# A change to a kernel

A Trainium2 kernel in Tile for eight cores. Each change is traced through the code before it is run; then its result is given, and at the end why.

## The reference

~~~python
import math
import jax, jax.numpy as jnp
from jax import lax
import numpy as np
D_MODEL = 2048
BATCH = 1
SEQ = 256
DEPTH = 1
N_META = 16
MIX_WIDTH = D_MODEL
POOL_WIDTH = MIX_WIDTH // 2
CONV_WIDTH = MIX_WIDTH - POOL_WIDTH
POOL_WINDOWS = (2, 4, 8, 16)
N_POOL_GROUPS = len(POOL_WINDOWS)
POOL_GROUP_DIM = POOL_WIDTH // N_POOL_GROUPS
CONV_HEADS = 8
CONV_KSIZE = 31
IN_WIDTH = POOL_WIDTH + 2 * CONV_WIDTH
PEER_HEADS = 8
PEER_NKEYS = 128
PEER_EXPERTS = PEER_NKEYS * PEER_NKEYS
PEER_QDIM = 256
PEER_HALF = PEER_QDIM // 2
PEER_TOPK = 16
PEER_ROWS = 16
RMS_EPS = 1e-6
LN_EPS = 1e-5
kernel_name = "hymba_pool_conformer_peer_block"
def rms_norm(x, g):
    xf = x.astype(jnp.float32)
    y = xf * lax.rsqrt(jnp.mean(xf * xf, axis=-1, keepdims=True) + RMS_EPS)
    return (y * g.astype(jnp.float32)).astype(x.dtype)
def layer_norm(x, g, b):
    xf = x.astype(jnp.float32)
    mu = jnp.mean(xf, axis=-1, keepdims=True)
    xc = xf - mu
    var = jnp.mean(xc * xc, axis=-1, keepdims=True)
    y = xc * lax.rsqrt(var + LN_EPS) * g.astype(jnp.float32) + b.astype(jnp.float32)
    return y.astype(x.dtype)
def causal_multiscale_pool(xp):
    T = xp.shape[1]
    xf = xp.astype(jnp.float32)
    c0 = jnp.concatenate([jnp.zeros_like(xf[:, :1]), jnp.cumsum(xf, axis=1)], axis=1)
    t = jnp.arange(T, dtype=jnp.int32)
    win = jnp.array(POOL_WINDOWS, dtype=jnp.int32)
    lo = jnp.maximum(t[:, None] + 1 - win[None, :], 0)
    g_idx = jnp.arange(N_POOL_GROUPS, dtype=jnp.int32)[None, :]
    window_sum = c0[:, 1:] - c0[:, lo, g_idx]
    count = (t[:, None] + 1 - lo).astype(jnp.float32)
    mean = window_sum / count[None, :, :, None]
    return (mean - xf).astype(xp.dtype)
def causal_depthwise_conv(x, w, b):
    C = x.shape[-1]
    K = w.shape[0]
    y = lax.conv_general_dilated(
        x, w[:, None, :], window_strides=(1,), padding=[(K - 1, 0)],
        dimension_numbers=("NWC", "WIO", "NWC"), feature_group_count=C)
    return y + b
def peer_ffn(xn, wq, keys, down, up):
    B, T, D = xn.shape
    q = (xn @ wq).reshape(B, T, PEER_HEADS, 2, PEER_HALF)
    s = jnp.einsum("bthpd,hpnd->bthpn", q, keys).astype(jnp.float32)
    sv, si = lax.top_k(s, PEER_TOPK)
    cand_score = (sv[..., 0, :, None] + sv[..., 1, None, :]).reshape(B, T, PEER_HEADS, PEER_TOPK * PEER_TOPK)
    cand_idx = (si[..., 0, :, None] * PEER_NKEYS + si[..., 1, None, :]).reshape(B, T, PEER_HEADS, PEER_TOPK * PEER_TOPK)
    top_score, pos = lax.top_k(cand_score, PEER_TOPK)
    expert_idx = jnp.take_along_axis(cand_idx, pos, axis=-1)
    gate = jax.nn.softmax(top_score, axis=-1).astype(xn.dtype)
    R = B * T
    nb = R // PEER_ROWS
    def block(args):
        xb, ib, gb = args
        u = jnp.take(down, ib, axis=0)
        hidden = jnp.einsum("rd,rhkd->rhk", xb, u)
        act = gb * jax.nn.gelu(hidden, approximate=False)
        v = jnp.take(up, ib, axis=0)
        return jnp.einsum("rhk,rhkd->rd", act, v)
    out = lax.map(block, (xn.reshape(nb, PEER_ROWS, D),
                          expert_idx.reshape(nb, PEER_ROWS, PEER_HEADS, PEER_TOPK),
                          gate.reshape(nb, PEER_ROWS, PEER_HEADS, PEER_TOPK)))
    return out.reshape(B, T, D)
def setup_float32(seed: int = 0) -> dict:
    key = jax.random.key(0)
    ks = jax.random.split(key, 20)
    f32 = jnp.float32
    D, L = D_MODEL, DEPTH
    def nrm(k, shape, scale):
        return jax.random.normal(k, shape, f32) * scale
    return {
        "x": nrm(ks[0], (BATCH, SEQ, D), 1.0),
        "meta_tokens": nrm(ks[1], (N_META, D), 1.0),
        "mix_norm_g": 1.0 + nrm(ks[2], (L, D), 0.02),
        "w_in": nrm(ks[3], (L, D, IN_WIDTH), D ** -0.5),
        "pool_w": nrm(ks[4], (L, N_POOL_GROUPS, POOL_GROUP_DIM, POOL_GROUP_DIM), POOL_GROUP_DIM ** -0.5),
        "pool_scale": 1.0 + nrm(ks[5], (L, POOL_WIDTH), 0.02),
        "conv_dw_w": nrm(ks[6], (L, CONV_KSIZE, CONV_WIDTH), CONV_KSIZE ** -0.5),
        "conv_dw_b": nrm(ks[7], (L, CONV_WIDTH), 0.02),
        "conv_ln_g": 1.0 + nrm(ks[8], (L, CONV_WIDTH), 0.02),
        "conv_ln_b": nrm(ks[9], (L, CONV_WIDTH), 0.02),
        "conv_pw_w": nrm(ks[10], (L, CONV_WIDTH, CONV_WIDTH), CONV_WIDTH ** -0.5),
        "conv_pw_b": nrm(ks[11], (L, CONV_WIDTH), 0.02),
        "w_out": nrm(ks[12], (L, MIX_WIDTH, D), MIX_WIDTH ** -0.5),
        "ffn_norm_g": 1.0 + nrm(ks[13], (L, D), 0.02),
        "peer_wq": nrm(ks[14], (L, D, PEER_HEADS * PEER_QDIM), D ** -0.5),
        "peer_keys": nrm(ks[15], (L, PEER_HEADS, 2, PEER_NKEYS, PEER_HALF), PEER_HALF ** -0.5),
        "peer_down": nrm(ks[16], (L, PEER_EXPERTS, D), D ** -0.5),
        "peer_up": nrm(ks[17], (L, PEER_EXPERTS, D), 0.5),
        "final_norm_g": 1.0 + nrm(ks[18], (D,), 0.02),
    }
def reference_float32(x, meta_tokens, mix_norm_g, w_in, pool_w, pool_scale, conv_dw_w, conv_dw_b,
              conv_ln_g, conv_ln_b, conv_pw_w, conv_pw_b, w_out, ffn_norm_g, peer_wq,
              peer_keys, peer_down, peer_up, final_norm_g):
    B = x.shape[0]
    meta = jnp.broadcast_to(meta_tokens[None].astype(x.dtype), (B, N_META, D_MODEL))
    h = jnp.concatenate([meta, x], axis=1)
    T = h.shape[1]
    for l in range(DEPTH):
        hn = rms_norm(h, mix_norm_g[l])
        proj = hn @ w_in[l]
        xp = proj[..., :POOL_WIDTH]
        xa = proj[..., POOL_WIDTH:POOL_WIDTH + CONV_WIDTH]
        xg = proj[..., POOL_WIDTH + CONV_WIDTH:]
        pooled = causal_multiscale_pool(xp.reshape(B, T, N_POOL_GROUPS, POOL_GROUP_DIM))
        ya = jnp.einsum("btgc,gcd->btgd", pooled, pool_w[l]).reshape(B, T, POOL_WIDTH) * pool_scale[l]
        glu = xa * jax.nn.sigmoid(xg)
        cv = causal_depthwise_conv(glu, conv_dw_w[l], conv_dw_b[l])
        cv = jax.nn.silu(layer_norm(cv, conv_ln_g[l], conv_ln_b[l]))
        yb = cv @ conv_pw_w[l] + conv_pw_b[l]
        h = h + jnp.concatenate([ya, yb], axis=-1) @ w_out[l]
        h = h + peer_ffn(rms_norm(h, ffn_norm_g[l]), peer_wq[l], peer_keys[l], peer_down[l], peer_up[l])
    h = rms_norm(h, final_norm_g)
    return h[:, N_META:]
_drawn_inputs = setup_float32
def setup_float32(seed=0):
    import zlib
    import numpy as np
    out = dict(_drawn_inputs(seed))
    spreads = {}
    factors = {}
    for name, (base, spread) in spreads.items():
        noise = np.random.default_rng([zlib.crc32(name.encode()), seed]).standard_normal(out[name].shape)
        drawn = base * np.exp(spread * noise) if base else spread * noise
        out[name] = __import__('jax').numpy.asarray(drawn.astype(out[name].dtype))
    for name, factor in factors.items():
        out[name] = (out[name] * factor).astype(out[name].dtype)
    return out
def setup_inputs():
    return {k: jnp.asarray(v).astype(jnp.bfloat16) for k, v in setup_float32(0).items()}
def reference(**inputs):
    out = reference_float32(**{k: v.astype(jnp.float32) for k, v in inputs.items()})
    return jax.tree.map(lambda v: v.astype(jnp.bfloat16), out)
~~~

## The kernel

This version passes the check below. Parts that the changes do not touch are left out, as marked.

~~~python
from contextlib import ExitStack
from concourse import mybir
import concourse.bass as bass
BF = mybir.dt.bfloat16
F32 = mybir.dt.float32
U32 = mybir.dt.uint32
ALU = mybir.AluOpType
AF = mybir.ActivationFunctionType
AX = mybir.AxisListType
X8 = ("core_a", "core_b", "hbm")
RG = [list(range(8))]
P = 128
D = 2048
T = 256
NM = 16
TT = T + NM
RMS_EPS = 1e-6
LN_EPS = 1e-5
NEG = -3.0e38
DEPTH = 3
RING = 6
WQ_AT = (8, 9, 10, 11)
def input_shard_spec():
    return {
        "conv_dw_w": (None, None, X8),
        "conv_dw_b": (None, X8),
        "pool_scale": (None, X8),
        "conv_pw_w": (None, None, X8),
        "conv_pw_b": (None, X8),
        "w_out": (None, None, X8),
        "ffn_norm_g": (None, X8),
        "final_norm_g": (X8,),
        "peer_wq": (None, None, X8),
        "peer_keys": (None, X8, None, None, None),
        "peer_down": (None, X8, None),
        "peer_up": (None, X8, None),
    }
def kernel(tc, ins, outs):
# ... lines 39 to 43 left out
    SYNC = mybir.DependencyInfo(mybir.DependencyClass.Sync, mybir.DependencyReason.DATA)
    chain = []
    class Ordered:
        def __init__(self, eng):
            self.eng = eng
        def __getattr__(self, op):
            f = getattr(self.eng, op)
            def call(*args, **kw):
                return tc.keep_in_program_order(f(*args, **kw))
            return call
    pe, dve, act_, pool, sp = (Ordered(e) for e in (nc.tensor, nc.vector, nc.scalar, nc.gpsimd, nc.sync))
    act_.preload_act_table(AF.Silu)
    def load(dst, src, paced=True):
        i = sp.dma_start(out=dst, in_=src)
        if paced:
            if len(chain) >= DEPTH:
                tc.add_manual_dep(i.ins, chain[-DEPTH].ins.name, SYNC, reason="pace loads")
            chain.append(i)
        return i
    with tc.sbuf_pool(name="persist", bufs=1) as pp:
        def T1(shape, dt, name):
            return pp.tile(shape, dt, name=name)
# ... lines 66 to 74 left out
        dT = T1([P, 8, 2048], F32, "dT")
        dTv = dT[:].rearrange("p k e -> p (k e)").bitcast(BF).rearrange("p (k e two) -> p k e two", k=8, two=2)
        gel = [T1([P, 2048], BF, f"gel{a}") for a in range(2)]
        act = [T1([P, 16, P], BF, f"act{a}") for a in range(2)]
        wq = T1([P, 16, 256], BF, "wq")
        keysT = T1([P, 2, P], F32, "keysT")
        h2t = T1([P, 2, 256], F32, "h2t")
        gfin = T1([P, 256], F32, "gfin")
        rs3 = T1([P, 2], F32, "rs3")
        ident = T1([P, P], BF, "ident")
        identf = T1([P, P], F32, "identf")
        onesf = T1([P, P], F32, "onesf")
        onesb = T1([P, 1], BF, "onesb")
# ... lines 88 to 90 left out
        def rsqrt(ap, n):
            pool.tensor_tensor(ap, ap, mhalf[:, 0:n], ALU.pow)
        with tc.collective(replica_groups=RG, sems=16,
                           shared_outs=[t[:] for t in f1 + b1 + f3 + bk]) as cc, ExitStack() as ctx:
            sems = list(cc.sems)
            sent = {}
            def gather(dst, src, k):
                sent[k] = dst, cc.remote_dma_broadcast_einops(dst, src, remote_sem=sems[k], repeat="R p f -> S p R f")
            def scatter(dst, src, k):
                sent[k] = dst, cc.remote_dma_broadcast_einops(dst, src, remote_sem=sems[k],
                                                              rearrange="R p S f -> S p R f")
            def arrive(k):
                dst, n = sent[k]
                cc.wait_inc(sems[k], n, acquire=[dst])
            ptp = ctx.enter_context(tc.psum_pool(name="ptp", bufs=2))
            with tc.psum_pool(name="pfl", bufs=2) as pfl, tc.psum_pool(name="pmm", bufs=4) as pmm:
                ring = []
                wqsrc = ins["peer_wq"][0].rearrange("(r p two) c -> p r (two c)", p=P, two=2)
                dnt = pp.tile([P, RING, 512], F32, name="dnt")
                evac = [0]
                late_loads = []
                def next_piece():
                    n = len(ring)
                    if n == 32:
                        return
                    if n in WQ_AT:
                        q = WQ_AT.index(n)
                        load(wq[:, 4 * q:4 * q + 4].rearrange("p (r two) c -> p r (two c)", two=2),
                             wqsrc[:, 2 * q:2 * q + 2])
                    i, b = n // 2, n % 2
                    load(dnt[:, n % RING, :].bitcast(BF), ins["peer_down"][0, i * P:(i + 1) * P, b * 1024:(b + 1) * 1024])
                    ring.append(n)
                def fill(cnt, engines="DA", defer=False):
                    todo = []
                    for _ in range(cnt):
                        n = evac[0]
                        if n == 32:
                            break
                        evac[0] += 1
                        i, b = n // 2, n % 2
                        t = pfl.tile([P, 512], F32, name="tf")
                        for k in range(4):
                            pe.transpose(t[:, k * P:(k + 1) * P], dnt[:, n % RING, k * P:(k + 1) * P], identf[:])
                        todo.append((t[:].rearrange("p (k e) -> p k e", k=4),
                                     dT[:, b * 4:(b + 1) * 4, i * P:(i + 1) * P], engines[n % len(engines)]))
                        if not defer:
                            drain(todo)
                    return todo
                def drain(todo):
                    while todo:
                        src, dst, eng = todo.pop(0)
                        if eng == "A":
                            act_.copy(dst, src)
                        else:
                            dve.tensor_copy(dst, src)
                        next_piece()
                        if late_loads:
                            late_loads[0](2 if len(ring) < 32 else 4)
                def MM():
                    return pmm.tile([P, 512], F32, name="mm")
                def TP():
                    return ptp.tile([P, 1024], BF, name="tp")
                hg = lambda a, k: V16(f3[a])[:, k // 2, (k % 2) * P:(k % 2 + 1) * P]
                def scores(a):
                    arrive(4 + a)
                    st3 = T1([P, 1], F32, f"st3{a}")
                    dve.tensor_reduce(st3[:], f3[a][:, :, 128:129].rearrange("p r s -> p s r"), AX.X, ALU.add)
                    dve.tensor_scalar(rs3[:, a:a + 1], st3[:], 1.0 / D, RMS_EPS, ALU.mult, ALU.add)
                    rsqrt(rs3[:, a:a + 1], 1)
                    qT = pp.tile([P, 2, P], F32, name="qT")
                    pq = MM()
                    for q in range(2):
                        for k in range(16):
                            pe.matmul(pq[:, q * P:(q + 1) * P], wq[:, k, q * P:(q + 1) * P], hg(a, k),
                                             start=(k == 0), stop=(k == 15))
                    act_.copy(qT[:], pq[:, 0:256].rearrange("p (a b) -> p a b", a=2))
                    s = T1([P, 2, P], F32, f"s{a}")
                    ps = MM()
                    for q in range(2):
                        pe.matmul(ps[:, q * P:(q + 1) * P], qT[:, q, :], keysT[:, q, :], start=True, stop=True)
                    act_.activation(s[:], ps[:, 0:256].rearrange("p (q n) -> p q n", q=2), AF.Copy,
                                         scale=rs3[:, a:a + 1])
                    return s
                def top16(vals, idx, src, tmp):
                    dve.max(out=vals[:, 0:8], in_=src)
                    dve.match_replace(tmp, vals[:, 0:8], src, NEG)
                    dve.max(out=vals[:, 8:16], in_=tmp)
                    dve.max_index(idx[:, 0:8], vals[:, 0:8], src)
                    dve.max_index(idx[:, 8:16], vals[:, 8:16], tmp)
                pack = [T1([P, 3, 16], BF, f"pack{a}") for a in range(2)]
# ... lines 181 to 183 left out
                def lists(a, s):
                    s2 = work[:].rearrange("p (q n) -> p q n", q=2)
                    for q in range(2):
                        top16(v[a][:, q], vi[a][:, q], s[:, q], s2[:, q])
                def route(a):
                    tv = T1([P, 16], F32, f"tv{a}")
                    pos = T1([P, 16], U32, f"pos{a}")
                    cand = pp.tile([P, 256], F32, name="cand")
                    cand2 = work
                    dve.tensor_tensor(cand[:].rearrange("p (i j) -> p i j", i=16),
                                      v[a][:, 0, :].unsqueeze(2).to_broadcast([P, 16, 16]),
                                      v[a][:, 1, :].unsqueeze(1).to_broadcast([P, 16, 16]), ALU.add)
                    top16(tv[:], pos[:], cand[:], cand2[:])
                    nm = T1([P, 1], F32, f"nm{a}")
                    dve.tensor_scalar(nm[:], tv[:, 0:1], -0.5, None, ALU.mult)
                    ex = T1([P, 16], F32, f"ex{a}")
                    act_.activation(ex[:], tv[:], AF.Tanh, scale=0.5, bias=nm[:])
                    den = T1([P, 16], F32, f"den{a}")
                    sm = T1([P, 1], F32, f"sm{a}")
                    vif = T1([P, 2, 16], BF, f"vif{a}")
                    ji = T1([P, 2, 16], U32, f"ji{a}")
                    jf = T1([P, 2, 16], BF, f"jf{a}")
                    eq = work[:].bitcast(BF).rearrange("p (q i j) -> p q i j", q=2, i=16)
                    dve.tensor_copy(vif[:], vi[a][:])
                    dve.tensor_scalar(ji[:, 0, :], pos[:], 4, None, ALU.logical_shift_right)
                    dve.tensor_scalar(ji[:, 1, :], pos[:], 15, None, ALU.bitwise_and)
                    dve.tensor_copy(jf[:], ji[:])
                    for q in range(2):
                        dve.tensor_tensor(eq[:, q], jf[:, q].unsqueeze(2).to_broadcast([P, 16, 16]),
                                          iota[:, 0:16].unsqueeze(1).to_broadcast([P, 16, 16]), ALU.is_equal)
                        dve.tensor_tensor(eq[:, q], eq[:, q],
                                          vif[:, q].unsqueeze(1).to_broadcast([P, 16, 16]), ALU.mult)
                        with nc.allow_low_precision("indices below 128 are exact"):
                            dve.tensor_reduce(pack[a][:, q, :], eq[:, q], AX.X, ALU.add)
                    dve.tensor_scalar(den[:], ex[:], -1.0, 1.0, ALU.mult, ALU.add)
                    dve.reciprocal(den[:], den[:])
                    dve.scalar_tensor_tensor(ex[:], ex[:], 1.0, den[:], ALU.add, ALU.mult, accum_out=sm[:])
                    dve.reciprocal(sm[:], sm[:])
                    dve.tensor_scalar(pack[a][:, 2, :], ex[:], sm[:], None, ALU.mult)
                def send_routes(a):
                    t = TP()
                    pe.transpose(t[0:48, 0:P], pack[a][:].rearrange("p v k -> p (v k)"), ident[:])
                    dve.tensor_copy(pk[a][:], t[0:48, 0:P])
                    n = 0
                    for w in range(3):
                        n += cc.remote_dma_broadcast_einops(bk[a][:, w, :], pk[a][w * 16:(w + 1) * 16, :],
                                                            remote_sem=sems[6 + a], repeat="R k t -> S (R k) t")
                    sent[6 + a] = bk[a][:], n
                GSs = wq[:].rearrange("p (a s h) t -> p a s (h t)", a=2, s=8)
                def gates_mine(a):
                    arrive(6 + a)
                    mine = T1([P, 3, 16], F32, f"mine{a}")
                    dve.tensor_copy(mine[:], bk[a][:, :, bass.ds(pid * 16, 16)])
                    return mine
                def gates(a, mine, t4):
                    GSv = GSs[:, a].rearrange("p s (i t) -> p s i t", t=16)
                    A = pp.tile([P, 4, P], BF, name="A")
                    B = pp.tile([P, 4, P], BF, name="B")
# ... lines 242 to 251 left out
                def send_gates(a):
                    scatter(V16(f1[a])[:, :, 0:256], GSs[:, a], 8 + a)
                def hidden(a, j, part=None):
                    if part != 1:
                        hidden.ph = MM()
                    ph = hidden.ph
                    for k in range(0 if part != 1 else 8, 16 if part != 0 else 8):
                        pe.matmul(ph[:], hg(a, k), dTv[:, k // 2, j * 512:(j + 1) * 512, k % 2], start=(k == 0), stop=(k == 15))
                    if part != 0:
                        act_.activation(gel[a][:, j * 512:(j + 1) * 512], ph[:], AF.Gelu, scale=rs3[:, a:a + 1])
                def gated(a):
                    arrive(8 + a)
                    G = V16(f1[a])[:, :, 0:256].rearrange("p r (i t) -> p i r t", t=16)
# ... lines 265 to 274 left out
                with tc.sbuf_pool(name="early", bufs=1) as ep:
                    def E1(shape, dt, name):
                        return ep.tile(shape, dt, name=name)
                    junk = E1([P, 256], BF, "junk")
                    dve.memset(junk[:], 0.0)
                    def warm(n):
                        t = MM()
                        for _ in range(n):
                            pe.matmul(t[:, 0:256], junk[:, 0:P], junk[:], start=True, stop=True)
                    warm(15)
                    spare = lambda k: dT[:, k, 1024:2048].bitcast(BF)
                    xt = [spare(a) for a in range(2)]
                    mt = wq[0:NM, 0:8, :].rearrange("p a b -> p (a b)")
                    mt2 = E1([P, 256], BF, "mt2")
                    win = [spare(2 + j).rearrange("p (k c) -> p k c", k=16) for j in range(3)]
                    vr1 = E1([48, P], BF, "vr1")
                    vr2 = E1([22, P], BF, "vr2")
                    vcol = E1([P, 72], F32, "vcol")
                    wsrc = ins["w_in"][0].rearrange("(k p) c -> p k c", p=P)
                    rows = lambda ap, n: ap.rearrange("(a b) -> a b", a=n) if len(ap.shape) == 1 else ap
                    act_.dma_start(out=vr1[0:16, :], in_=rows(ins["mix_norm_g"][0], 16))
                    load(xt[0], ins["x"][0, 0:P, :], False)
                    act_.dma_start(out=vr1[16:47, :], in_=ins["conv_dw_w"][0])
                    act_.dma_start(out=vr1[47:48, :], in_=rows(ins["conv_dw_b"][0], 1))
                    load(mt2[:], ins["meta_tokens"][:, :].flatten().rearrange("(p f) -> p f", p=P), False)
                    load(mt, ins["meta_tokens"][:, :], False)
                    load(win[1], wsrc[:, :, bass.ds(pid * P + 1024, P)], False)
                    load(win[2], wsrc[:, :, bass.ds(pid * P + 2048, P)], False)
                    load(win[0], wsrc[:, :, bass.ds(pid * P, P)], False)
                    load(xt[1], ins["x"][0, P:T, :], False)
                    def small_loads():
                        for r0, n, ap in ((0, 8, ins["conv_ln_g"][0]), (8, 8, ins["conv_ln_b"][0]),
                                          (16, 1, ins["pool_scale"][0]), (17, 1, ins["conv_pw_b"][0]),
                                          (18, 2, ins["ffn_norm_g"][0].rearrange("(p two) -> two p", two=2)), (20, 2, ins["final_norm_g"][:])):
                            pool.dma_start(out=vr2[r0:r0 + n, :], in_=rows(ap, n))
                    pwl = E1([P, 2, P], BF, "pwl")
                    pww = E1([P, 8, P], BF, "pww")
                    xo = E1([P, 2, 256], BF, "xo")
                    wo = E1([P, 16, 256], BF, "wo")
                    keyt = E1([P, 2, P], BF, "keyt")
                    load(pww[:], ins["conv_pw_w"][0].rearrange("(k p) c -> p k c", p=P))
                    load(pwl[:], ins["pool_w"][0, bass.ds(grp, 1), :, bass.ds(half * P, P)]
                         .rearrange("o (j p) c -> p (o j) c", p=P))
                    load(xo[:], ins["x"][0].rearrange("(a p) d -> p a d", p=P)[:, :, bass.ds(pid * 256, 256)])
                    load(keyt[:], ins["peer_keys"][0, 0].rearrange("q n d -> n q d"))
                    wosrc = ins["w_out"][0].rearrange("(k p) c -> p k c", p=P)
                    pool.memset(onesf[:], 1.0)
                    pool.affine_select(out=identf[:], in_=onesf[:], compare_op=ALU.is_equal, fill=0.0, base=0,
                                            pattern=[[-1, P]], channel_multiplier=1)
                    pool.tensor_copy(ident[:], identf[:])
# ... lines 325 to 341 left out
                    V = lambda c: vcol[:, c:c + 1]
# ... lines 343 to 349 left out
                    def stats(a):
                        if a == 0:
                            act_.activation(gel[1][:, 0:256], mt2[:], AF.Square, accum_out=ssq[:, 2:3])
                            act_.activation(gel[0][:, 0:D], xt[0], AF.Square, accum_out=ssq[:, 0:1])
                            pm_ = MM()
                            pe.matmul(pm_[0:NM, 0:1], sel8[:], ssq[:, 2:3], start=True, stop=True)
                            dve.tensor_scalar(rc[0:NM, 2:3], pm_[0:NM, 0:1], 1.0 / D, RMS_EPS, ALU.mult, ALU.add)
                            dve.tensor_scalar(rc[:, 0:1], ssq[:, 0:1], 1.0 / D, RMS_EPS, ALU.mult, ALU.add)
                            pool.tensor_tensor(rc[:, 0:3:2], rc[:, 0:3:2], mhalf[:, 0:2], ALU.pow)
                        else:
                            act_.activation(gel[0][:, 0:D], xt[1], AF.Square, accum_out=ssq[:, 1:2])
                            dve.tensor_scalar(rc[:, 1:2], ssq[:, 1:2], 1.0 / D, RMS_EPS, ALU.mult, ALU.add)
                            rsqrt(rc[:, 1:2], 1)
                    def spread(a):
                        if a == 0:
                            dve.tensor_scalar(dg[0:NM, 0:NM], identf[0:NM, 0:NM], rc[0:NM, 2:3], None, ALU.mult)
                        c0, c1 = (0, NM + P) if a == 0 else (NM + P, TT)
                        dve.tensor_scalar(dg[:, c1 - P:c1], identf[:], rc[:, a:a + 1], None, ALU.mult)
                        prs = MM()
                        pe.matmul(prs[:, 0:c1 - c0], onesf[:], dg[:, c0:c1], start=True, stop=True)
                        dve.tensor_copy(rstd[:, c0:c1], prs[:, 0:c1 - c0])
                    def transposes(a, between=None):
                        gain = lambda k0, kn, w: vcol[:, k0:k0 + kn].unsqueeze(2).to_broadcast([P, kn, w])
                        for b in range(2):
                            t = TP()
                            for k in range(8):
                                pe.transpose(t[:, k * P:(k + 1) * P], xt[a][:, (b * 8 + k) * P:(b * 8 + k + 1) * P], ident[:])
                            if between:
                                between()
                                between = None
                            if b == 0:
                                dve.tensor_tensor(xT[:, 0:8, NM + a * P:NM + (a + 1) * P],
                                                  t[:].rearrange("p (k t) -> p k t", k=8), gain(0, 8, P), ALU.mult)
                                continue
                            for k in range(8):
                                dst, src = xT[:, 8 + k, NM + a * P:NM + (a + 1) * P], t[:, k * P:(k + 1) * P]
                                if k < 6:
                                    act_.activation(dst, src, AF.Copy, scale=V(8 + k))
                                else:
                                    dve.tensor_scalar(dst, src, V(8 + k), None, ALU.mult)
                        if a == 0:
                            t = TP()
                            for k in range(16):
                                pe.transpose(t[:, k * NM:(k + 1) * NM], mt[:, k * P:(k + 1) * P], ident[0:NM, 0:NM])
                            dve.tensor_tensor(xT[:, :, 0:NM], t[:, 0:16 * NM].rearrange("p (k t) -> p k t", k=16),
                                              gain(0, 16, NM), ALU.mult)
                    for _ in range(RING):
                        next_piece()
                    for q in range(4):
                        load(wo[:, 4 * q:4 * q + 4], wosrc[:, 4 * q:4 * q + 4])
                    diag = E1([P, 31, P], BF, "diag")
                    def taps(eng, k0, k1):
                        for k in range(k0, k1):
                            eng.tensor_scalar(diag[:, k, :], ident[:], V(16 + k), 0.5, ALU.mult, ALU.mult)
                    taps(pool, 0, 14)
                    taps(dve, 14, 18)
                    transposes(0)
                    stats(0)
                    taps(dve, 18, 25)
                    spread(0)
                    small_loads()
                    taps(dve, 25, 31)
                    xgn = E1([P, TT], F32, "xgn")
                    xan = E1([P, TT], F32, "xan")
                    th = E1([P, TT], F32, "th")
                    glu = E1([P, 30 + TT], BF, "glu")
                    xp = E1([P, TT], F32, "xp")
                    S = E1([P, 4, TT], F32, "S")
                    sq = E1([P, T], BF, "sq")
                    pool.memset(glu[:, 0:30], 0.0)
                    def span(a):
                        return (0, NM + P) if a == 0 else (NM + P, TT)
                    def proj(a, j):
                        c0, c1 = span(a)
                        pj = MM()
                        for k in range(16):
                            pe.matmul(pj[:, 0:c1 - c0], win[j][:, k, :], xT[:, k, c0:c1], start=(k == 0), stop=(k == 15))
                        return pj[:, 0:c1 - c0]
                    def gated_unit(a, pa, pg):
                        c0, c1 = span(a)
                        dve.tensor_tensor(xgn[:, c0:c1], pg, rstd[:, c0:c1], ALU.mult)
                        act_.activation(th[:, c0:c1], xgn[:, c0:c1], AF.Tanh, scale=0.5)
                        dve.tensor_tensor(xan[:, c0:c1], pa, rstd[:, c0:c1], ALU.mult)
                        dve.scalar_tensor_tensor(glu[:, 30 + c0:30 + c1], th[:, c0:c1], 1.0, xan[:, c0:c1],
                                                 ALU.add, ALU.mult)
                    def pooled(a, pp_):
                        c0, c1 = span(a)
                        t0 = NM + a * P
                        dve.tensor_tensor(xp[:, c0:c1], pp_, rstd[:, c0:c1], ALU.mult)
                        sh, lo = 1, 0
                        for w in range(4):
                            src = xp[:] if w == 0 else S[:, w - 1, :]
                            lo += sh
                            b0 = max(lo, c0)
                            dve.tensor_tensor(S[:, w, b0:c1], src[:, b0:c1], src[:, b0 - sh:c1 - sh], ALU.add)
                            sh *= 2
                        dve.scalar_tensor_tensor(
                            V16(p1[a])[:, P:2 * P], S[:, bass.ds(grp, 1), t0:t0 + P].rearrange("p o t -> p (o t)"),
                            isel[:], xp[:, t0:t0 + P], ALU.mult, ALU.subtract)
                    def conv(a):
                        t0 = NM + a * P
                        pcv = MM()
                        for k in range(31):
                            pe.matmul(pcv[:, 0:P], diag[:, k, :], glu[:, t0 + k:t0 + k + P],
                                      start=(k == 0), stop=(k == 30))
                        return pcv
                    def send_conv_begin(a, pcv):
                        pv = V16(p1[a])
                        act_.activation(pv[:, 0:P], pcv[:, 0:P], AF.Identity, bias=V(47))
                        act_.activation(sq[:, a * P:(a + 1) * P], pcv[:, 0:P], AF.Square, bias=V(47))
                        def end():
                            pst = MM()
                            pe.matmul(pst[:, 0:1], pv[:, 0:P], onesb[:], start=True, stop=True)
                            pe.matmul(pst[:, 1:2], sq[:, a * P:(a + 1) * P], onesb[:], start=True, stop=True)
                            dve.tensor_copy(p1[a][:, 128:130], pst[:, 0:2])
                            gather(f1[a][:], p1[a][:], a)
                        return end
                    xres = E1([P, 2, T], BF, "xres")
                    def own_vectors():
                        tps = TP()
                        pe.transpose(tps[:, 0:22], vr2[:], ident[0:22, 0:22])
                        dve.tensor_copy(vcol[:, 48:70], tps[:, 0:22])
                        t = TP()
                        for q in range(2):
                            pe.transpose(t[:, q * P:(q + 1) * P], keyt[:, q, :], ident[:])
                        act_.copy(keysT[:], t[:, 0:256].rearrange("p (a b) -> p a b", a=2))
                        t = TP()
                        for dt in range(2):
                            for a in range(2):
                                pe.transpose(t[:, (dt * 2 + a) * P:(dt * 2 + a + 1) * P],
                                                    xo[:, a, dt:256:2], ident[:])
                        dve.tensor_copy(xres[:], t[:, 0:512].rearrange("p (a b) -> p a b", a=2))
                    def mix_stats(a):
                        arrive(a)
                        st = E1([P, 2], F32, f"st{a}")
                        dve.tensor_reduce(st[:], f1[a][:, :, 128:130].rearrange("p r s -> p s r"), AX.X, ALU.add)
                        mu = E1([P, 2], F32, f"mu{a}")
                        m2 = E1([P, 1], F32, f"m2{a}")
                        dve.tensor_scalar(mu[:], st[:], 1.0 / 1024, None, ALU.mult)
                        dve.scalar_tensor_tensor(m2[:], mu[:, 0:1], mu[:, 0:1], mu[:, 1:2], ALU.mult, ALU.subtract)
                        dve.tensor_scalar(mu[:, 1:2], m2[:], -1.0, LN_EPS, ALU.mult, ALU.add)
                        rsqrt(mu[:, 1:2], 1)
                        dg2 = E1([P, 2, P], F32, f"dg2{a}")
                        poolg = E1([P, 2, P], BF, f"poolg{a}")
                        dve.tensor_scalar(dg2[:, 0, :], identf[:], mu[:, 0:1], None, ALU.mult)
                        dve.tensor_copy(poolg[:], V16(f1[a])[:, bass.ds(grp * 2, 2), P:2 * P])
                        dve.tensor_scalar(dg2[:, 1, :], identf[:], mu[:, 1:2], None, ALU.mult)
                        return poolg, dg2
                    def mix_bcast(a, st):
                        poolg, dg2 = st
                        pbc = MM()
                        pe.matmul(pbc[:, 0:256], onesf[:], dg2[:].rearrange("p a b -> p (a b)"), start=True, stop=True)
                        return poolg, pbc
                    def mix_pool(a, st):
                        pya = MM()
                        for j in range(2):
                            pe.matmul(pya[:, 0:P], pwl[:, j, :], st[0][:, j, :], start=(j == 0), stop=(j == 1))
                        act_.activation(p2[a][:, 0:P], pya[:, 0:P], AF.Copy, scale=V(64))
                    def mix_norm(a, st, q):
                        fb = V16(f1[a])
                        lnb = st[1][:, 0:256].rearrange("p (a b) -> p a b", a=2)
                        z = act[a][:].rearrange("p a b -> p (a b)").bitcast(F32).rearrange("p (r t) -> p r t", r=8)
                        cvn = gel[a][:, 0:1024].rearrange("p (r t) -> p r t", r=8)
                        r = slice(4 * q, 4 * q + 4)
                        dve.tensor_tensor(z[:, r], fb[:, r, 0:P], lnb[:, 0:1, :].to_broadcast([P, 4, P]), ALU.subtract)
                        dve.tensor_tensor(z[:, r], z[:, r], lnb[:, 1:2, :].to_broadcast([P, 4, P]), ALU.mult)
                        for rr in range(4 * q, 4 * q + 4):
                            act_.activation(cvn[:, rr], z[:, rr], AF.Silu, scale=V(48 + rr), bias=V(56 + rr))
                        return cvn
                    def mix_out(a, cvn):
                        pyb = MM()
                        for k in range(8):
                            pe.matmul(pyb[:, 0:P], pww[:, k, :], cvn[:, k, :], start=(k == 0), stop=(k == 7))
                        dve.tensor_scalar(p2[a][:, P:2 * P], pyb[:, 0:P], V(65), None, ALU.add)
                        gather(b1[a][:], p2[a][:], 2 + a)
                    xa0 = proj(0, 1)
                    xg0 = proj(0, 2)
                    gated_unit(0, xa0, xg0)
                    xp0 = proj(0, 0)
                    pcv0 = conv(0)
                    pooled(0, xp0)
                    stats(1)
                    spread(1)
                    transposes(1, send_conv_begin(0, pcv0))
                    h2own = E1([P, 2, T], F32, "h2own")
                    sqh = E1([P, 2, T], BF, "sqh")
                    def project(a):
                        arrive(2 + a)
                        cs = slice(a * P, (a + 1) * P)
                        pv = V16(p3[a])
                        ph = MM()
                        for dt in range(2):
                            pe.matmul(ph[:, dt * P:(dt + 1) * P], ident[:], xres[:, dt, cs], start=True, stop=False)
                            for k in range(16):
                                rhs = b1[a][:, k, 0:P] if k < 8 else b1[a][:, k - 8, P:2 * P]
                                pe.matmul(ph[:, dt * P:(dt + 1) * P], wo[:, k, dt:256:2], rhs, start=False, stop=(k == 15))
                        h2 = ph[:, 0:256].rearrange("p (a b) -> p a b", a=2)
                        act_.activation(sqh[:, :, cs], h2, AF.Square)
                        for dt in range(2):
                            dve.tensor_scalar(pv[:, dt * P:(dt + 1) * P], h2[:, dt], V(66 + dt), None, ALU.mult)
                        pst = MM()
                        for dt in range(2):
                            pe.matmul(pst[:, 0:1], sqh[:, dt, cs], onesb[:], start=(dt == 0), stop=(dt == 1))
                        dve.tensor_copy(p3[a][:, 128:129], pst[:, 0:1])
                        gather(f3[a][:], p3[a][:, 0:129], 4 + a)
                        return h2
                    def residual(a, h2):
                        cs = slice(a * P, (a + 1) * P)
                        act_.copy(h2own[:, :, cs], h2)
                        pr = MM()
                        for dt in range(2):
                            pe.transpose(pr[:, dt * P:(dt + 1) * P], h2own[:, dt, cs], identf[:])
                        act_.copy(h2t[:, a, :].rearrange("p (c two) -> p two c", two=2),
                                  pr[:, 0:256].rearrange("p (two c) -> p two c", two=2))
                    own_vectors()
                    xa1 = proj(1, 1)
                    xg1 = proj(1, 2)
                    mix0 = mix_stats(0)
                    gated_unit(1, xa1, xg1)
                    mix0 = mix_bcast(0, mix0)
                    xp1 = proj(1, 0)
                    pcv1 = conv(1)
                    cvn0 = mix_norm(0, mix0, 0)
                    end1 = send_conv_begin(1, pcv1)
                    mix_norm(0, mix0, 1)
                    pooled(1, xp1)
                    end1()
                    mix_pool(0, mix0)
                    todo = fill(2, "DA", True)
                    mix_out(0, cvn0)
                    drain(todo)
                    todo = fill(2, "DA")
                    mix1 = mix_stats(1)
                    h20 = project(0)
                    mix1 = mix_bcast(1, mix1)
                    cvn1 = mix_norm(1, mix1, 0)
                    mix_norm(1, mix1, 1)
                    residual(0, h20)
                    mix_pool(1, mix1)
                    todo = fill(2, "DA", True)
                    mix_out(1, cvn1)
                    drain(todo)
                    act_.preload_act_table(AF.Gelu)
                    fill(4, "DA")
                    dg9 = E1([P, 2, P], F32, "dg9")
                    for dt in range(2):
                        dve.tensor_scalar(dg9[:, dt, :], identf[:], V(68 + dt), None, ALU.mult)
                    pg9 = MM()
                    pe.matmul(pg9[:, 0:256], onesf[:], dg9[:].rearrange("p a b -> p (a b)"), start=True, stop=True)
                    act_.copy(gfin[:], pg9[:, 0:256])
                    fill(4, "DA")
                    s0 = scores(0)
                    lists(0, s0)
                    hidden(0, 0)
                    h21 = project(1)
                    residual(1, h21)
                    route(0)
                    fill(4, "A")
                    hidden(0, 1, 0)
                    send_routes(0)
                    hidden(0, 1, 1)
                    s1 = scores(1)
                with tc.sbuf_pool(name="late", bufs=1, reuse_waits="tile") as lp:
                    def L1(shape, dt, name):
                        return lp.tile(shape, dt, name=name)
                    ups = [L1([P, D], BF, f"up{i}") for i in range(16)]
                    up_pieces = iter([(i, b) for i in range(16) for b in range(2)])
                    def load_ups(n):
                        for _ in range(n):
                            i, b = next(up_pieces, (None, None))
                            if i is not None:
                                load(ups[i][:, b * 1024:(b + 1) * 1024],
                                     ins["peer_up"][0, i * P:(i + 1) * P, b * 1024:(b + 1) * 1024])
                    late_loads.append(load_ups)
                    load_ups(6)
                    lists(1, s1)
                    hidden(1, 0)
                    mine0 = gates_mine(0)
                    gates(0, mine0, 0)
                    fill(2, "A")
                    gates(0, mine0, 1)
                    fill(1, "A")
                    hidden(1, 1, 0)
                    gates(0, mine0, 2)
                    hidden(1, 1, 1)
                    gates(0, mine0, 3)
                    send_gates(0)
                    route(1)
                    fill(4, "A")
                    hidden(0, 2)
                    send_routes(1)
                    hidden(1, 2)
                    fill(3, "A")
                    mine1 = gates_mine(1)
                    gates(1, mine1, 0)
                    fill(2, "A")
                    gates(1, mine1, 1)
                    fill(32, "A")
                    hidden(0, 3, 0)
                    gates(1, mine1, 2)
                    hidden(0, 3, 1)
                    gates(1, mine1, 3)
                    send_gates(1)
                    hidden(1, 3)
                    gated(0)
                    fin = [act[a][:].rearrange("p i t -> p (i t)") for a in range(2)]
            with tc.psum_pool(name="pup", bufs=6, reuse_waits="tile") as pu:
                acc = [[pu.tile([P, 512], F32, name="u", tag="u") for c in range(4)] for a in range(2)]
                def up(a, i0=0, i1=16):
                    for i in range(i0, i1):
                        for c in range(4):
                            pe.matmul(acc[a][c][:], act[a][:, i, :], ups[i][:, c * 512:(c + 1) * 512],
                                      start=(i == 0), stop=(i == 15))
                def partials(a):
                    RS = gel[a][:].rearrange("p (s d) -> p s d", s=8)
                    for c in range(4):
                        if c % 2:
                            act_.copy(gel[a][:, c * 512:(c + 1) * 512], acc[a][c][:])
                        else:
                            dve.tensor_copy(gel[a][:, c * 512:(c + 1) * 512], acc[a][c][:])
                    scatter(b1[a][:], RS, 10 + a)
                def combine(a):
                    arrive(10 + a)
                    psm = pu.tile([P, 512], F32, name="u", tag="u")
# ... lines 674 to 679 left out
                def finish(a):
                    arrive(12 + a)
                    st9 = pp.tile([P, 1], F32, name=f"st9{a}")
# ... lines 683 to 705 left out
~~~

## The check

Each version is built for the chip and then run in the instruction-level simulator with its race detector on. The run must end, and the outputs must be finite and agree with the reference within bounds. A version can fail by a data race, a semaphore race, a deadlock, NaN or inf, wrong values, a read of memory that it has not written, or a refusal by the build. The simulator fills memory that was never written with NaN and refuses most reads of bytes that still belong to an earlier tile. Tile gives a tile its slot at its first write; tiles of one tag take their slots in the order in which the code first writes them, while other ready work may be reordered; a deadlock over slots is found when the kernel is built.

## Change 1, to the kernel above

~~~diff
--- before.py
+++ after.py
@@ -19,7 +19,7 @@
 NEG = -3.0e38
 DEPTH = 3
 RING = 6
-WQ_AT = (8, 9, 10, 11)
+WQ_AT = (7, 8, 9, 10)
 def input_shard_spec():
     return {
         "conv_dw_w": (None, None, X8),
@@ -109,6 +109,9 @@
                 dnt = pp.tile([P, RING, 512], F32, name="dnt")
                 evac = [0]
                 late_loads = []
+                first = []
+                def slot(n):
+                    return first[0][:, n, :] if n < RING else dnt[:, n % RING, :]
                 def next_piece():
                     n = len(ring)
                     if n == 32:
@@ -118,7 +121,7 @@
                         load(wq[:, 4 * q:4 * q + 4].rearrange("p (r two) c -> p r (two c)", two=2),
                              wqsrc[:, 2 * q:2 * q + 2])
                     i, b = n // 2, n % 2
-                    load(dnt[:, n % RING, :].bitcast(BF), ins["peer_down"][0, i * P:(i + 1) * P, b * 1024:(b + 1) * 1024])
+                    load(slot(n).bitcast(BF), ins["peer_down"][0, i * P:(i + 1) * P, b * 1024:(b + 1) * 1024])
                     ring.append(n)
                 def fill(cnt, engines="DA", defer=False):
                     todo = []
@@ -130,7 +133,7 @@
                         i, b = n // 2, n % 2
                         t = pfl.tile([P, 512], F32, name="tf")
                         for k in range(4):
-                            pe.transpose(t[:, k * P:(k + 1) * P], dnt[:, n % RING, k * P:(k + 1) * P], identf[:])
+                            pe.transpose(t[:, k * P:(k + 1) * P], slot(n)[:, k * P:(k + 1) * P], identf[:])
                         todo.append((t[:].rearrange("p (k e) -> p k e", k=4),
                                      dT[:, b * 4:(b + 1) * 4, i * P:(i + 1) * P], engines[n % len(engines)]))
                         if not defer:
@@ -393,10 +396,12 @@
                                 pe.transpose(t[:, k * NM:(k + 1) * NM], mt[:, k * P:(k + 1) * P], ident[0:NM, 0:NM])
                             dve.tensor_tensor(xT[:, :, 0:NM], t[:, 0:16 * NM].rearrange("p (k t) -> p k t", k=16),
                                               gain(0, 16, NM), ALU.mult)
-                    for _ in range(RING):
+                    first.append(E1([P, RING, 512], F32, "first"))
+                    for n in range(2 * RING):
                         next_piece()
-                    for q in range(4):
-                        load(wo[:, 4 * q:4 * q + 4], wosrc[:, 4 * q:4 * q + 4])
+                        if n == 3:
+                            for q in range(4):
+                                load(wo[:, 4 * q:4 * q + 4], wosrc[:, 4 * q:4 * q + 4])
                     diag = E1([P, 31, P], BF, "diag")
                     def taps(eng, k0, k1):
                         for k in range(k0, k1):
@@ -405,10 +410,7 @@
                     taps(dve, 14, 18)
                     transposes(0)
                     stats(0)
-                    taps(dve, 18, 25)
-                    spread(0)
-                    small_loads()
-                    taps(dve, 25, 31)
+                    taps(dve, 18, 31)
                     xgn = E1([P, TT], F32, "xgn")
                     xan = E1([P, TT], F32, "xan")
                     th = E1([P, TT], F32, "th")
@@ -523,14 +525,19 @@
                         dve.tensor_scalar(p2[a][:, P:2 * P], pyb[:, 0:P], V(65), None, ALU.add)
                         gather(b1[a][:], p2[a][:], 2 + a)
                     xa0 = proj(0, 1)
+                    spread(0)
+                    small_loads()
                     xg0 = proj(0, 2)
                     gated_unit(0, xa0, xg0)
                     xp0 = proj(0, 0)
                     pcv0 = conv(0)
                     pooled(0, xp0)
                     stats(1)
+                    send_conv_begin(0, pcv0)()
                     spread(1)
-                    transposes(1, send_conv_begin(0, pcv0))
+                    transposes(1)
+                    own_vectors()
+                    todo = fill(2, "A", True)
                     h2own = E1([P, 2, T], F32, "h2own")
                     sqh = E1([P, 2, T], BF, "sqh")
                     def project(a):
@@ -561,9 +568,9 @@
                             pe.transpose(pr[:, dt * P:(dt + 1) * P], h2own[:, dt, cs], identf[:])
                         act_.copy(h2t[:, a, :].rearrange("p (c two) -> p two c", two=2),
                                   pr[:, 0:256].rearrange("p (two c) -> p two c", two=2))
-                    own_vectors()
                     xa1 = proj(1, 1)
                     xg1 = proj(1, 2)
+                    drain(todo)
                     mix0 = mix_stats(0)
                     gated_unit(1, xa1, xg1)
                     mix0 = mix_bcast(0, mix0)
@@ -575,40 +582,38 @@
                     pooled(1, xp1)
                     end1()
                     mix_pool(0, mix0)
-                    todo = fill(2, "DA", True)
+                    todo = fill(2, "D", True)
                     mix_out(0, cvn0)
                     drain(todo)
-                    todo = fill(2, "DA")
+                    fill(3, "DA")
                     mix1 = mix_stats(1)
                     h20 = project(0)
                     mix1 = mix_bcast(1, mix1)
                     cvn1 = mix_norm(1, mix1, 0)
                     mix_norm(1, mix1, 1)
+                    mix_pool(1, mix1)
+                    todo = fill(2, "D", True)
+                    mix_out(1, cvn1)
+                    act_.preload_act_table(AF.Gelu)
+                    drain(todo)
                     residual(0, h20)
-                    mix_pool(1, mix1)
-                    todo = fill(2, "DA", True)
-                    mix_out(1, cvn1)
-                    drain(todo)
-                    act_.preload_act_table(AF.Gelu)
-                    fill(4, "DA")
                     dg9 = E1([P, 2, P], F32, "dg9")
                     for dt in range(2):
                         dve.tensor_scalar(dg9[:, dt, :], identf[:], V(68 + dt), None, ALU.mult)
                     pg9 = MM()
                     pe.matmul(pg9[:, 0:256], onesf[:], dg9[:].rearrange("p a b -> p (a b)"), start=True, stop=True)
                     act_.copy(gfin[:], pg9[:, 0:256])
-                    fill(4, "DA")
+                    fill(2, "D")
                     s0 = scores(0)
                     lists(0, s0)
+                    route(0)
                     hidden(0, 0)
+                    fill(5, "A")
                     h21 = project(1)
                     residual(1, h21)
-                    route(0)
+                    hidden(0, 1)
+                    send_routes(0)
                     fill(4, "A")
-                    hidden(0, 1, 0)
-                    send_routes(0)
-                    hidden(0, 1, 1)
-                    s1 = scores(1)
                 with tc.sbuf_pool(name="late", bufs=1, reuse_waits="tile") as lp:
                     def L1(shape, dt, name):
                         return lp.tile(shape, dt, name=name)
@@ -621,7 +626,8 @@
                                 load(ups[i][:, b * 1024:(b + 1) * 1024],
                                      ins["peer_up"][0, i * P:(i + 1) * P, b * 1024:(b + 1) * 1024])
                     late_loads.append(load_ups)
-                    load_ups(6)
+                    load_ups(4)
+                    s1 = scores(1)
                     lists(1, s1)
                     hidden(1, 0)
                     mine0 = gates_mine(0)
~~~

### Trace

1. Hunks in order.
 - `WQ_AT` becomes (7, 8, 9, 10): when the four `wq` quarters are loaded.
 - `first` and `slot(n)`: pieces 0..5 live in a new tile, later ones in `dnt[:, n % RING, :]`. The load in `next_piece` and the transposes in `fill` use `slot(n)`.
 - `first` is an E1 tile [128, 6, 512] F32, 12 KiB per partition. `next_piece` is called 12 times up front instead of 6, with the `wo` loads after the fourth.
 - `taps(dve, 18, 31)` is merged; `spread(0)` and `small_loads()` move after `proj(0, 1)`.
 - `send_conv_begin(0, pcv0)()` runs before `spread(1)`; `own_vectors` and a deferred `fill(2, "A", True)` move ahead of `xa1` (tags "tf", "tp", "mm").
 - Fills are recounted, and `residual(0)` moves behind `mix_out(1)` ("mm" slots).
 - `route(0)`, `hidden(0, 1)` and `send_routes(0)` are reordered; `scores(1)` moves into the late scope and `load_ups(6)` becomes 4.

2. `wq` and `mt`. Who else owns the bytes of `wq` early on? `mt = wq[0:NM, 0:8, :]` is the staging area for the meta tokens, written by `load(mt, ins["meta_tokens"]...)`. Its printed reader is in `transposes(0)`: `pe.transpose(t[:, k * NM:...], mt[:, k * P:...], ident[0:NM, 0:NM])`. The new loop runs `next_piece` for n = 0..11 before `transposes(0)`. At n = 7, q = 0 and `load(wq[:, 0:4]...)` is issued; at n = 8, q = 1 and `wq[:, 4:8]` is loaded. Those two cover all 8 x 256 = 2048 columns of `mt`, on partitions 0..15 among others.

3. Was it so before the change? There the loop stopped at n = 5, so n = 8 came only from a `drain` after `transposes(0)`. Now the program order is: meta load, `wq` load, transpose. Tile follows that order by write-after-write and read-after-write dependencies, so nothing is unordered; the transpose simply reads `peer_wq`. `xT[:, :, 0:16]` then holds query weights of size about 0.02 in place of tokens of size about 1, while the scale still comes from `mt2`. The conv (31 taps) and the pool windows carry this into the first tokens of the output. The values are finite.

4. The ring, by hand. After the loop `ring` has 12 entries: `first` slots 0..5 hold pieces 0..5, and `dnt` slots 0..5 hold pieces 6..11. `fill(2, "A", True)` transposes pieces 0 and 1 and sets `evac[0]` to 2. `drain(todo)` copies piece 0 out, then calls `next_piece` with n = 12. `slot(12)` is `dnt[:, 0, :]`, which holds piece 6. Has piece 6 been transposed? No; `evac[0]` is 2. The second drain puts piece 13 over piece 7 in slot 1.

5. Following that on: each drain of piece m loads piece m + 12 into `dnt` slot m % 6, over piece m + 6. When `fill` reaches n = 6, drains 0..5 have run and `slot(6)` holds piece 12, whose bytes go into the `dT` place of piece 6 (i = 3, b = 0). At n = 19, `slot(19)` is slot 1, last loaded at drain 13 with piece 25. At n = 25 drain 19 has loaded piece 31, which is slot 1's last load, so that piece is right, and so are 26..31. Which ones are wrong? The pieces whose successor at +6 exists, 6..25. Twenty of the 32 pieces of `peer_down` are therefore replaced by others. In drains 0 to 5 the load has no pending reader of the old piece to wait for, and from drain 6 on it waits for transposes that stand earlier in the code, so no cycle and no race arises. The result is finite and wrong.

6. `hidden` coverage. Fills before `hidden(0, 0)`: 2 + 2 + 3 + 2 + 2 = 11, and 8 are needed. Before `hidden(0, 1)`: 11 + 5 = 16, exactly the 16 needed. The later `fill(4, "A")` reaches 20; then 2, 1 and 4 give 27, and `hidden(0, 2)` needs 24. `fill(32)` closes the rest. Columns from 1024 up, which hold `xt` and `win`, are first written at n = 16, after `proj(1, 0)`.

7. PSUM "mm", 4 slots, around the moved `residual(0)`. Tiles in order: `ph` of `project(0)`, `pst`, `pbc`, `pya`, `pyb`. `ph` keeps its slot until its last reader, `act_.copy(h2own[:, :, cs], h2)`, which stands later in the code than `pyb`. Can ACT reach it? Ahead of it on ACT stand the `Silu` calls, the `mix_pool` activation and the preload; the drain there uses "D". None needs `pyb`, so ACT does not wait for PE's `pyb`. No cycle shows.

8. "tf", 2 slots: the deferred pair is drained before the next `fill`. In `own_vectors` the third TP tile waits for the first's copy, which stands earlier on DVE. `vr2` is loaded by `small_loads()` before `own_vectors` reads it, and `rstd` is written by `spread(0)` before `gated_unit(0, ...)`.

9. Space: `first` adds 12 KiB to the early pool, which closes before the late pool with 64 KiB of `ups` opens. The printed early tiles come to roughly 50 KiB without it, so about 62 KiB stands against a later 64 KiB. Some tiles are in left-out lines, so no full total can be formed, and nothing printed exceeds the limit. Operands keep their engine and dtype. `scores(1)` still uses the persist pool and the open "mm" tag. The lines of `gates` and `gated` are partly left out; the verdict does not need them.

10. Weighing: two faults are certain on every schedule, since both are in program order. The meta tokens are overwritten by `peer_wq` before their transposes, and `dnt` pieces 6..25 are overwritten before theirs. Neither gives NaN, an unordered access or a stall. The run should end with finite outputs far from the reference.

Verdict before the run: it gives wrong values (chance of passing: 3 in 100).

### Result

The version gave wrong values.

~~~text
AssertionError: relative error 2.120942e-01 > 2e-2
assert 0.2120941774199643 < 0.02
~~~

## Trying a fix

Steps 2 to 5 found both faults behind the relative error of 2.120942e-01 against 2e-2. A repair must hold `peer_wq` back until `transposes(0)` has read `mt`, and hold piece n from 12 on until piece n - 6 is transposed, keeping `first` and twelve up-front pieces.

~~~diff
--- before.py
+++ after.py
@@ -20,5 +20,5 @@
 DEPTH = 3
 RING = 6
-WQ_AT = (7, 8, 9, 10)
+WQ_AT = (12, 13, 14, 15)
 def input_shard_spec():
     return {
@@ -115,5 +115,5 @@
                 def next_piece():
                     n = len(ring)
-                    if n == 32:
+                    if n == 32 or n >= max(2 * RING, evac[0] + RING):
                         return
                     if n in WQ_AT:
~~~

Drains 0 to 5 now load nothing; drain 6 loads piece 12, and drain 25 loads piece 31. The `wq` quarters come at drains 6 to 9; eleven drains precede `scores(0)`. The `ups` loads number 4 + 10 + 28, above the 32 needed. No bytes or PSUM tiles are added. The main risk is a stall or a fault in left-out lines that the wrong values hid. Chance of passing: 88 in 100.

The patched version passed the check.

The run confirms that both hunks together remove the wrong values; neither was tried alone, nor the patched version on a chip. They cure both overwrites, but leave `first` idle after piece 5, cut the lead from twelve pieces to six and load `wq` later than the first kernel did. "Must" is too strong: `mt` could move, and pieces 12..17 could reuse `first`. "The `ups` loads number 4 + 10 + 28" counts requests; `up_pieces` yields 32.

## Why change 1 failed

Tile orders a write and a read of the same bytes as the code issues them, so a load put ahead of the read wins. In the first kernel six ring slots were refilled only after their own drain, and `wq` loading began at n = 8, after `transposes(0)`. Both overwrites follow from that enforced order, so a chip would lose the same pieces and the same meta tokens.

The trace in hindsight. The trace's verdict was right, and steps 2 to 5 decided it; the patched version has neither fault. Step 9 is false in "printed early tiles come to roughly 50 KiB without it, so about 62 KiB": the printed E1 declarations sum to 40,100 bytes, about 39 KiB, and to 52,388 with the 12,288 of `first`, about 51 KiB; tiles such as `xT` are declared in left-out lines. Step 9 is also false in "Operands keep their engine": the changed `fill` arguments move copies, for example piece 0 from `dve.tensor_copy` under "DA" to `act_.copy` under "A". In step 5 "that piece is right" holds only of piece 31: at n = 25 slot 1 holds piece 31, so piece 25 is wrong, as that step's count says. The recounts hold: pieces 6..25 in step 5, and fills of 11, 16, 20 and 27 in step 6. Step 6 is false in "`fill(32)` closes the rest": after 27 come `fill(3, "A")` and `fill(2, "A")`, which reach 32, so `fill(32, "A")` finds nothing left. Step 1 is false in saying that `own_vectors` moves ahead of `xa1`: its call stood between `transposes(1, ...)` and `xa1` before the change too, and only the deferred `fill` is new there. Both versions reached their end, which bears out steps 7 and 9 in expecting no deadlock and no space refusal. How the error divides between the two faults stays open.

To carry over. When more pieces are prefetched than before, run the slot index for each refill after the prefetch and check that the last read of the slot's previous holder stands before that refill in the code; check too that buffers loaded at fixed piece numbers are not still staging other data.
